# A change to a kernel

A Trainium2 kernel in raw Bass. Each change is traced through the code before it is run; then its result is given, and at the end why.

## The inputs

From the reference program:

~~~python
D_MODEL = 1024
BATCH = 1
SEQ = 256
DEPTH = 1
MEM_LEN = 256
HEAD_DIM = 64
N_HEADS = D_MODEL // HEAD_DIM
N_KV_GROUPS = 4
HEADS_PER_GROUP = N_HEADS // N_KV_GROUPS
CMP_BLOCK = 32
CMP_STRIDE = 16
SEL_BLOCK = 64
SEL_TOP_N = 16
WINDOW = 512
Q_BLOCK = 128
SEL_Q_CHUNK = 16
CONV_CH = D_MODEL
CONV_WIDTH = 31
X_HEADS = 4
X_HEAD_DIM = D_MODEL // X_HEADS
D_FF = int(math.ceil(8 * D_MODEL / 3 / 256)) * 256
REL_BUCKETS = 32
REL_MAX_DIST = 128
EPS = 1e-6
SPLIT_SIZES = (
    2 * CONV_CH,
    N_HEADS * HEAD_DIM,
    N_KV_GROUPS * HEAD_DIM,
    N_KV_GROUPS * HEAD_DIM,
    N_KV_GROUPS * HEAD_DIM,
    N_KV_GROUPS * HEAD_DIM,
    N_KV_GROUPS * HEAD_DIM,
    N_KV_GROUPS * HEAD_DIM,
    3 * N_HEADS,
    D_MODEL,
    D_MODEL,
)
N_IN = sum(SPLIT_SIZES)
SPLIT_POINTS = tuple(int(v) for v in np.cumsum(SPLIT_SIZES)[:-1])
D_MIX = D_MODEL
D_A = D_MIX // 2
D_B = D_MIX - D_A
A_GROUPS = 8
A_GROUP_DIM = D_A // A_GROUPS
CHUNK = 128
B_HEADS = 8
N_KEYS = 128
def setup_inputs(seed=0):
    out = dict(first_inputs(seed))
    for name, value in second_inputs(seed + 1).items():
        if name != "x":
            out[name + "_2"] = value
    return out
def setup_inputs(seed=0):
    import zlib
    import numpy as np
    out = dict(_drawn_inputs(seed))
    spreads = {}
    factors = {'norm_mix_g': 3.104,
     'conv_ln_g': 2.726,
     'norm_x_g': 6.649,
     'ln_v_g_2': 10.55,
     'ln_v_b_2': 9.861,
     'b_spatial_2': 10.412,
     'out_norm_a_g_2': 10.774,
     'out_norm_b_g_2': 10.305,
     'norm2_g_2': 9.936,
     'final_norm_g_2': 8.178,
     'conv_dw_b': 3.234,
     'conv_ln_b': 4.726,
     'norm_ffn_g': 4.305}
    for name, (base, spread) in spreads.items():
        noise = np.random.default_rng([zlib.crc32(name.encode()), seed]).standard_normal(out[name].shape)
        drawn = base * np.exp(spread * noise) if base else spread * noise
        out[name] = __import__('jax').numpy.asarray(drawn.astype(out[name].dtype))
    for name, factor in factors.items():
        out[name] = (out[name] * factor).astype(out[name].dtype)
    return out
~~~

## The kernel

This version passes the check below. Parts that the changes do not touch are left out, as marked.

~~~python
from contextlib import ExitStack
import math
import numpy as np
import concourse.bass as bass
from concourse import mybir
F32 = mybir.dt.float32
F32R = mybir.dt.float32r
U32 = mybir.dt.uint32
ALU = mybir.AluOpType
ACT = mybir.ActivationFunctionType
AX = mybir.AxisListType.X
# ... lines 12 to 18 stand in the diff
EPS = 1e-6
NEG = -1e30
MAX_FLOOR = -1e29
G, R, HD = 4, 4, 64
NH = G * R
CONV_W = 31
CMP_BLOCK, CMP_STRIDE = 32, 16
NCMP = (S - CMP_BLOCK) // CMP_STRIDE + 1
XH, XHD = 4, 256
FC = 22
H2, HD2 = 8, 64
PH, TOPK, NK = 8, 16, 128
NEXP = 128
EARLY = NEXP // 2
TB = 4
BLOCKS = S // TB
STAGES = [("xk", 8), ("xv", 8), ("kc", 2), ("vc", 2), ("uconv", 16), ("q", 8), ("ks", 2), ("kw", 2), ("gates", 1), ("v", 4),
          ("gattn", 8), ("gconv", 8), ("pwout", 16), ("xq", 8), ("xo", 8),
          ("ffn", 3 * FC), ("va", 4), ("q2", 4), ("k2", 4), ("ua", 4), ("v2", 4), ("wout2", 8),
          ("wq2", 2 * PH), ("expert_u", NEXP), ("expert_v", NEXP)]
FIRST, UNITS = {}, 0
HEADS_ALONE = (5, 10, 15)
GATE_UNITS = 16 - len(HEADS_ALONE)
PWOUT = [(0, 0), (0, 1), (0, 2), (1, 0), (0, 3), (1, 1), (0, 4), (1, 2), (0, 5), (1, 3), (0, 6), (1, 4), (0, 7), (1, 5), (1, 6), (1, 7)]
for _name, _n in STAGES:
    FIRST[_name] = UNITS
    UNITS += _n
(G_MIX, G_X, G_FFN, G_FINAL, G_NORM1, G_NORM2, CONV_B, CONV_LNG, CONV_LNB, G_OUT2, G_BOTH) = range(11)
def build(nc, stream, xT_d, memT_d, cols_d, dw_d, onehot_d, relb_d, pos_d, w1_d, w2_d, ident_d, iota_d,
          lnv_d, rope_d, wsT_d, bs_d, lc_d, skT_d, fg_d, out_d):
    ctx = ExitStack()
    with ctx:
        def sb(name, shape, dt=F32):
            return ctx.enter_context(nc.sbuf_tensor(name, shape, dt))
        def sem(name):
            return ctx.enter_context(nc.semaphore(name))
# ... lines 55 to 91 left out
        bias = at(17408, NH, 384)
# ... lines 93 to 100 left out
        cmid = at(32040, 2, G * NCMP)
        posterm = at(32160, 2)
        kcmp = at(32164, 2 * NCMP)
        gates = at(32194, 3, NH, TT)
# ... lines 105 to 109 left out
        onehot = at(6144, 512)
        relb = at(6656, NH)
        brow = at(6688, 512)
# ... lines 113 to 125 left out
        tmpA = at(18432, TT, 512)
        tmpB = at(19456, TT, 512)
        prob2 = at(20480, 2, 512)
        pT2 = at(21504, 8, 512)
        rinv8 = at(13480, 8, 2)
        qq = at(16384, 2 * PH, S)
        eq = at(16384, P, TOPK)
        prod = at(18432, PH, TOPK, TOPK)
        sc = at(20480, TT, 2 * PH, NK)
        cand = at(20480, TT * PH, TOPK, TOPK)
        rest = at(24576, 256)
        val = at(24832, TT, PH, 2, TOPK)
        idx = at(25344, TT, PH, 2, TOPK).bitcast(U32)
        idxf = at(25856, TT, PH, 2, TOPK)
        cval = at(26368, TT * PH, TOPK)
        cidx = at(26624, TT * PH, TOPK).bitcast(U32)
        cpart = at(26880, 2, TT * PH * TOPK).bitcast(U32)
        cpartf = at(27392, 2, TT * PH * TOPK)
        pick = at(27904, 3, TT, PH * TOPK)
        psm = at(28672, TT * PH)
        iota = at(28688, P)
        skT = at(28816, 2, P)
        iota_k = sb("iota_k", [P, P])
        wall = at(0, P, S)
        act_hot = act2[:].rearrange("p a (b i) -> p (a b) i", i=NEXP)
        std_hot = std[:].rearrange("p (b i) -> p b i", i=NEXP)
        row_hot = [[act_hot[:, j, :] for j in range(TB)], [std_hot[:, 0, :], std_hot[:, 1, :], ident[:], ones[:]]]
        fin = at(0, TT, D)
# ... lines 154 to 160 stand in the diff
        unit_done = sem("unit_done")
        bank_free = [sem(f"bank_free{b}") for b in range(8)]
        act_seq, dve_seq, pool_seq = sem("act_seq"), sem("dve_seq"), sem("pool_seq")
        consts_in, const2_in, lnv_in = sem("consts_in"), sem("const2_in"), sem("lnv_in")
        x_in, mem_in = sem("x_in"), [sem("mem_first"), sem("mem_second")]
        onehot_in = sem("onehot_in")
        w1_in = sem("w1_in")
        init = sem("init")
        norm_sq = sem("norm_sq")
        col_sum = sem("col_sum")
        col_std = sem("col_std")
        silu_done = sem("silu_done")
        ffn_prod = sem("ffn_prod")
        norm_sum = sem("norm_sum")
        norm_out = sem("norm_out")
        opnd_hi = sem("opnd_hi")
        opnd_ready = sem("opnd_ready")
# ... lines 178 to 184 stand in the diff
        cmp_o = sem("cmp_o")
        taps = sem("taps")
        scores = sem("scores")
        biased = sem("biased")
        exped = sem("exped")
        scale_ready = sem("scale_ready")
        scaled = sem("scaled")
        probsT = sem("probsT")
        attended = sem("attended")
        conv_sum = sem("conv_sum")
        conv_cent = sem("conv_cent")
        conv_sq = sem("conv_sq")
        csum_done = sem("csum_done")
        csum_seq = sem("csum_seq")
        y_split = sem("y_split")
        wout_bank = sem("wout_bank")
        conv_var = sem("conv_var")
        conv_ln = sem("conv_ln")
        conv_act = sem("conv_act")
        y_ready = sem("y_ready")
        xs = sem("xs")
        xs_max = sem("xs_max")
        xs_rinv = sem("xs_rinv")
        xs_scaled = sem("xs_scaled")
        xpt = sem("xpt")
        xo_done = sem("xo_done")
        xo_ready = sem("xo_ready")
        xo_bank = sem("xo_bank")
# ... lines 213 to 245 left out
        U = FIRST
# ... lines 247 to 255 left out
        def pwout_unit(kind, n):
            return U["pwout"] + PWOUT.index((kind, n))
# ... lines 258 to 262 left out
        def _(sp):
            def load(u, slot, guarded):
                if guarded:
                    sp.wait_ge(lo_ready, u - RING + 1)
                src = stream[u] if isinstance(u, int) else stream[bass.ds(u, 1)].rearrange("a p n -> p (a n)")
# ... lines 268 to 285 left out
        def _(pe):
# ... lines 287 to 303 left out
            def project_cols(u, b, name=None, first=None):
# ... lines 305 to 313 left out
                m.then_inc(unit_done, 1)
# ... lines 315 to 319 left out
            def row_unit(u0, j, b, first=None):
# ... lines 321 to 333 left out
                m.then_inc(unit_done, 1)
# ... lines 335 to 358 left out
            take(2, "brow")
            pe.matmul(bank[2][0:NH, :], relb[0:32], onehot[0:32], start=True, stop=True).then_inc(brow_done, 1)
            pe.wait_ge(init, 2)
            norm(N_MIX)
            project_rows(U["xv"], 0, "xv0")
            project_rows(U["xv"] + 4, 2, "xv1")
            for name in ("kc", "vc", "uconv", "q", "ks", "kw"):
# ... lines 366 to 372 left out
            for l in range(CMP_BLOCK // 2):
                for kv in range(2):
                    m = pe.matmul(bank[kv][kv * HD:(kv + 1) * HD, 0:(G + 1) * NCMP], w1[:, kv, l, :],
                                  z[kv][:, :, 2 * l:2 * l + CMP_STRIDE * (NCMP - 1) + 1:CMP_STRIDE],
# ... lines 377 to 381 left out
            pe.matmul(bank[2][:, 0:G * NCMP], w2[0:HD, 0, :], cmid[0:HD, 0, :], start=True, stop=True).then_inc(cmp_o, 1)
            drained(1)
            take(3, "vcmp")
            for g in range(G):
                m = pe.matmul(bank[3][0:NCMP, g * HD:(g + 1) * HD], cmid[HD:P, 1, g * NCMP:(g + 1) * NCMP], w2[HD:P, 1, 0:HD],
# ... lines 387 to 392 left out
            def nsa_scores(pair):
# ... lines 394 to 401 left out
                for t in range(TT):
                    for hh in (2 * pair, 2 * pair + 1):
                        c, r, g, gp = head(hh)
                        m = pe.matmul(bank[2 * (hh % 2)][:, 384 + t * NCMP:384 + (t + 1) * NCMP], qT[r, c, t * P:(t + 1) * P],
                                      kcmp[r, gp * NCMP:(gp + 1) * NCMP], start=True, stop=True)
                        if t == TT - 1:
                            m.then_inc(scores, 1)
            def nsa_transposes(hh):
                s = hh % 2
                pe.wait_ge(scaled, hh + 1)
                for b in range(2):
# ... lines 413 to 417 left out
                    m = pe.transpose(bank[4 + b][0:NCMP, 384:512], prob[:, s, 768 + b * NCMP:768 + (b + 1) * NCMP], ident[:])
                m.then_inc(probsT, 1)
            def nsa_values(pair):
# ... lines 421 to 434 left out
                for hh in both:
                    c, r, g, gp = head(hh)
                    pe.matmul(o[r, 0:S], vcmp[0:NCMP, gp, r], pT[0:NCMP, hh % 2, :, 384:512], start=False, stop=True,
# ... lines 438 to 441 left out
            for t in range(TT):
                t0 = slice(t * P, (t + 1) * P)
                take(4 + t, ("gates", t))
                for c in range(KC):
                    n0 = slice(c * P, c * P + 3 * NH)
                    o, s = bank[4 + t][:, 0:3 * NH], u % RING
# ... lines 448 to 450 left out
            m.then_inc(unit_done, 1)
# ... lines 452 to 456 left out
            for pair in range(NH // 2):
                nsa_transposes(2 * pair)
                if pair + 1 < NH // 2:
# ... lines 460 to 475 left out
            def rows_out(u, n, xh, xl, name, landed_bank):
# ... lines 477 to 486 left out
                m.then_inc(unit_done, 1)
            for kind, n in PWOUT:
                u = pwout_unit(kind, n)
                if kind == 0:
# ... lines 491 to 556 left out
            def ffn_up(u, slot, b, free, first=None):
# ... lines 558 to 566 left out
                m.then_inc(unit_done, 1)
            def ffn_down(u, slot, f, par, first=False, last=False):
# ... lines 569 to 576 left out
                m.then_inc(unit_done, 1)
# ... lines 578 to 714 left out
            def expert_up(u, slot, b, free, first=None):
# ... lines 716 to 723 left out
                m.then_inc(unit_done, 1)
# ... lines 725 to 759 left out
            def expert_down(u, slot, n, par, last=False):
# ... lines 761 to 763 left out
                    t0 = slice(t * P, (t + 1) * P)
                    for half in range(2):
                        n0 = slice(half * 512, (half + 1) * 512)
                        o = bank[2 * t + half][:, :]
                        pe.matmul(o, h_hi[:, par, t0], w_hi[:, slot, n0], start=False, stop=False, skip_group_check=True)
                        pe.matmul(o, h_hi[:, par, t0], w_lo[:, slot, n0], start=False, stop=False, skip_group_check=True)
                        m = pe.matmul(o, h_lo[:, par, t0], w_hi[:, slot, n0], start=False, stop=last, skip_group_check=True)
                    if last and t == 0:
                        m.then_inc(fin_bank, 1)
                m.then_inc(unit_done, 1)
            u0 = U["expert_v"]
            with pe.Fori(0, NEXP // RING - 1) as i:
                for k in range(RING):
                    expert_down(i * RING + (u0 + k), (u0 + k) % RING, i * RING + k, k % 2)
            for n in range(NEXP - RING, NEXP):
                expert_down(u0 + n, (u0 + n) % RING, n, n % 2, last=n == NEXP - 1)
        @block.gpsimd
        def _(pool):
            pool.wait_ge(mem_in[0], 16)
            pool.dma_start(xT, xT_d).then_inc(x_in, 16)
            pool.dma_start(onehot[0:32], onehot_d).then_inc(onehot_in, 16)
            pool.dma_start(relb[0:32], relb_d).then_inc(onehot_in, 16)
            pool.dma_start(cols[:, 0:10, :], cols_d).then_inc(consts_in, 16)
            pool.dma_start(ident[:], ident_d).then_inc(consts_in, 16)
            pool.dma_start(dw, dw_d).then_inc(consts_in, 16)
            pool.memset(ones[:], 1.0 / D).then_inc(init, 1)
            pool.memset(eps[:], EPS).then_inc(init, 1)
            pool.memset(vconv[:, :, 0:CONV_W - 1], 0.0).then_inc(init, 1)
            for kv in range(2):
# ... lines 793 to 807 stand in the diff
            pool.dma_start(w2[HD:P, 1, 0:HD], w2_d[1]).then_inc(w1_in, 16)
            for kv in range(2):
                pool.dma_start(z[kv][0:HD, G, 0:CMP_BLOCK], pos_d[kv]).then_inc(w1_in, 16)
                pool.dma_start(z[kv][HD:P, G, 0:CMP_BLOCK - 1], pos_d[kv][:, 1:CMP_BLOCK]).then_inc(w1_in, 16)
            for kv, (name, src) in enumerate((("kc", kcT), ("vc", vcT))):
                for j in range(2):
                    emptied(pool, (name, j))
                for odd in range(2):
# ... lines 816 to 823 stand in the diff
            for hh in range(NH):
                s = hh % 2
                pool.wait_ge(scale_ready, hh + 1)
                pool.wait_ge(exped, hh + 1)
                for b in range(3):
                    for t in range(TT):
                        n0, n1 = [(0, P), (P, 384)][t] if b < 2 else (t * NCMP, (t + 1) * NCMP)
# ... lines 831 to 836 stand in the diff
                        if pair == 0:
                            pool.tensor_tensor(csum, cacc[:, 0, :], cacc[:, 1, :], ALU.add).then_inc(csum_seq, 1)
                        else:
                            pool.wait_ge(csum_seq, 2 * pair - 1)
                            pool.tensor_tensor(csum, csum, cacc[:, 2 * pair, :], ALU.add).then_inc(csum_seq, 1)
                            pool.wait_ge(csum_seq, 2 * pair)
                            ins = pool.tensor_tensor(csum, csum, cacc[:, 2 * pair + 1, :], ALU.add)
                            ins.then_inc(csum_seq if pair < 3 else csum_done, 1)
            for h in range(XH):
                pool.wait_ge(xs_rinv, h + 1)
                emptied(pool, ("xs", h))
                for t in range(TT):
                    v = xprob[:, h % 2, t * S:(t + 1) * S]
                    ins = pool.tensor_scalar(v, v, rinv[:, h % 2, t:t + 1], 1.0, ALU.mult, ALU.mult)
                ins.then_inc(xs_scaled, 1)
            pool.wait_ge(norm_sum, 3)
            for dst, src in ((wsT, wsT_d), (rope, rope_d), (bs, bs_d), (lc, lc_d), (skT, skT_d), (iota, iota_d)):
                pool.dma_start(dst, src).then_inc(const2_in, 16)
            for n in range(2):
                pool.dma_start(lnv[:, n, :], lnv_d[n:n + 1, :].to_broadcast([P, 512])).then_inc(lnv_in, 16)
            for t in range(TT):
                emptied(pool, ("route", t))
            for n in range(BLOCKS):
                q = n % 2
                if n >= 2:
                    pool.wait_ge(wall_ps, n - 1)
                for j in range(TB):
                    token = slice(n * TB + j, n * TB + j + 1)
# ... lines 865 to 867 left out
            pool.dma_start(fg, fg_d.to_broadcast([P, D])).then_inc(fg_in, 16)
        @block.scalar
        def _(act):
            rounded, seq = [0], [0]
            def hi(u, slot):
                act.wait_ge(landed[slot], (u - slot) * (16 // RING) + 16)
                if not isinstance(u, int) or u >= RING:
                    act.wait_ge(unit_done, u - RING + 1)
                act.activation(w_hi[:, slot, :], raw[:, slot, :], ACT.Copy).then_inc(hi_ready, 1)
# ... lines 877 to 884 left out
            def from_unit(u):
                hi_to(u + RING)
                act.wait_ge(unit_done, u + 1)
            def copy_cols(name, n, dst, scale=1.0, func=ACT.Copy):
# ... lines 889 to 891 left out
            def copy_rows(name, first, dst, scale=1.0, func=ACT.Copy):
# ... lines 893 to 896 left out
            def norm(k, b=3):
                act.wait_ge(norm_sum, k + 1)
                act.activation(std[:], bank[b][:, 0:S], ACT.Sqrt, bias=eps[:, 0:1]).then_inc(bank_free[b], 1)
            def squares(c):
                act.activation(sq[:, c, :], xT[:, c, :], ACT.Square).then_inc(norm_sq, 1)
            def residual_squares(name):
                for j in range(KC):
                    hi_to(U[name] + j + RING)
                    emptied(act, (name, j))
                    squares(j)
            def scaled_operand(k, gain):
                operand(k, lambda c: xT[:, c, :], lambda c: None, scale=lambda c: cols[:, gain, c:c + 1])
            def operand(k, source, ready, first=0, scale=None):
                hi_to(FIRST_USE[k] + RING - 1)
                act.wait_ge(unit_done, FIRST_USE[k]) if FIRST_USE[k] else None
                for c in range(KC):
                    ready(c)
                    act.activation(a_hi[:, c, :], source(c), ACT.Copy, scale=1.0 if scale is None else scale(c))\
                       .then_inc(opnd_hi, 1)
            def normed_operand(k, n):
                operand(k, lambda c: hf[:, c, :], lambda c: act.wait_ge(norm_out, KC * n + c + 1))
            def row_std(v, n):
                act.wait_ge(stat_ready, n)
                act.activation(v, v, ACT.Sqrt, bias=eps[:, 0:1]).then_inc(stat_std, 1)
            for half in range(2):
                act.wait_ge(mem_in[half], 16)
                for c in range(half * KC // 2, (half + 1) * KC // 2):
                    act.activation(a_hi[:, c, :], hf[:, c, :], ACT.Copy).then_inc(opnd_hi, 1)
                hi_to(half + 1)
            hi_to(RING - 1)
            act.wait_ge(x_in, 16)
            act.activation(sq, xT, ACT.Square).then_inc(norm_sq, 1)
# ... lines 929 to 935 stand in the diff
                copy_rows(f"xv{half}", U["xv"] + 4 * half, [vx[:, t, half * 512:(half + 1) * 512] for t in range(TT)])
            act.wait_ge(consts_in, 48)
            normed_operand(O_MIX, 0)
            for name, dst in (("kc", kcT), ("vc", vcT)):
                for j in range(2):
                    copy_cols(name, j, dst[:, j, :])
            for j in range(KC):
                from_unit(U["uconv"] + 2 * j + 1)
                if j >= 2:
                    emptied(act, ("uconv", 2 * (j - 2)))
                b, _ = filled[("uconv", 2 * j + 1)]
                act.activation(act2[:, j % 2, :], bank[b][:, 0:S], ACT.Sigmoid).then_inc(bank_free[b], 1)
            for j in range(8):
                copy_cols("q", j, qT[:, j, :], scale=HD ** -0.5)
            for name, dst in (("ks", ksT), ("kw", kwT)):
                for j in range(2):
                    copy_cols(name, j, dst[:, j, :])
            for kv in range(2):
                act.wait_ge(cmp_h, kv + 1)
                r = slice(kv * HD, (kv + 1) * HD)
                after(act.activation(posterm[r, kv:kv + 1], bank[kv][r, G * NCMP:G * NCMP + 1], ACT.Copy))
                act.activation(cmid[r, kv, :], bank[kv][r, 0:G * NCMP], ACT.Silu, bias=posterm[r, kv:kv + 1])\
                   .then_inc(bank_free[kv], 1)
            act.wait_ge(cmp_o, 1)
            for odd in range(2):
                r = slice(odd * HD, (odd + 1) * HD)
                k4 = bank[2][r, 0:G * NCMP].rearrange("p (a o n) -> p a o n", a=2, o=2)[:, :, odd, :]
                ins = act.activation(kcmp[r, :].rearrange("p (a n) -> p a n", a=2), k4, ACT.Copy)
            ins.then_inc(bank_free[2], 1)
            act.wait_ge(cmp_o, 2)
            act.activation(vcmp[0:NCMP], bank[3][0:NCMP, 0:2 * P].rearrange("p (a b) -> p a b", a=2), ACT.Copy)\
               .then_inc(bank_free[3], 1)
            def nsa_exp(hh):
                s = hh % 2
                act.wait_ge(biased, hh + 1)
                for b in range(3):
                    for t in range(TT):
                        n0, n1 = [(0, P), (P, 384)][t] if b < 2 else (t * NCMP, (t + 1) * NCMP)
                        v = prob[:, s, 384 * b + n0:384 * b + n1]
                        k = 2 * b + t
                        ins = act.activation(v, v, ACT.Exp, bias=mx[:, s, k:k + 1], accum_out=sums[:, s, k:k + 1])
                ins.then_inc(exped, 1)
            from_unit(U["gates"])
            for t in range(TT):
                b, _ = filled[("gates", t)]
                act.activation(gates[:, :, :, t], bank[b][:, 0:3 * NH].rearrange("p (b h) -> p b h", b=3), ACT.Sigmoid)\
# ... lines 982 to 986 left out
            def gate_copy(n, b=7):
                act.wait_ge(unit_done, U["gattn"] + n + 1)
                dst = gatt[:, n, :] if n < KC else gcon[:, n - KC, :]
                act.activation(dst, bank[b][:, 0:S], ACT.Copy).then_inc(bank_free[b], 1)
            def probs_out(hh):
# ... lines 992 to 995 left out
                for b in range(2):
                    act.activation(pT[:, s, b, :], bank[4 + b][:, :], ACT.Copy).then_inc(bank_free[4 + b], 1)
            for pair in range(NH // 2):
# ... lines 999 to 1004 left out
                if pair + 1 < NH // 2:
# ... lines 1006 to 1008 left out
                if pair + 1 < NH // 2:
# ... lines 1010 to 1025 left out
            act.activation(std[:], bank[1][:, 0:S], ACT.Sqrt, bias=eps[:, 0:1]).then_inc(bank_free[1], 1)
            for c in range(KC):
                act.wait_ge(conv_ln, c + 1)
                act.activation(sq[:, c, :], hf[:, c, :], ACT.Silu, bias=cols[:, CONV_LNB, c:c + 1]).then_inc(conv_act, 1)
# ... lines 1030 to 1035 left out
            for i, (kind, n) in enumerate(PWOUT):
                hi_to(U["pwout"] + i + RING)
                if kind == 1 and n + 2 < KC or i == 1 or i == 2:
                    k = n + 2 if kind == 1 else i - 1
                    act.wait_ge(y_ready, k + 1)
                    if k >= 2:
                        act.wait_ge(unit_done, pwout_unit(1, k - 2) + 1)
                    act.activation(h_hi[:, k % 2, :], hf[:, k, :], ACT.Copy).then_inc(opnd_hi, 1)
            def tail_operand(name, k, gain, released):
                act.wait_ge(unit_done, FIRST_USE[k] - 1)
                for c in range(KC):
                    emptied(act, (name, c // 2))
                    if c == released:
                        act.wait_ge(unit_done, FIRST_USE[k])
                    act.activation(a_hi[:, c, :], xT[:, c, :], ACT.Copy, scale=cols[:, gain, c:c + 1]).then_inc(opnd_hi, 1)
# ... lines 1051 to 1053 left out
            def x_exp(h):
# ... lines 1055 to 1058 left out
                for t in range(TT):
                    ins = act.activation(xprob[:, s, t * S:(t + 1) * S], bank[6][:, t * S:(t + 1) * S], ACT.Exp,
                                         bias=mx[:, s, t:t + 1], accum_out=sums[:, s, t:t + 1])
                ins.then_inc(bank_free[6], 1)
            def x_copy(h):
# ... lines 1064 to 1066 left out
                act.activation(xpT[:, h % 2, :], bank[7][:, :], ACT.Copy).then_inc(bank_free[7], 1)
            def x_hi(h):
                for k in range(2):
# ... lines 1070 to 1072 left out
                    act.activation(dst[:, c, :], bank[(4 if h else 2) + k][:, 0:S], ACT.Copy).then_inc(opnd_hi, 1)
# ... lines 1074 to 1102 left out
            def ffn_hi(par, f):
                act.wait_ge(ffn_prod, f + 1)
                act.activation(h_hi[:, par, :], act2[:, par, :], ACT.Copy).then_inc(hid_hi, 1)
# ... lines 1106 to 1135 left out
            def copy_scaled(name, dst, col, func=ACT.Copy):
# ... lines 1137 to 1146 left out
            def rotated_copies(n):
                for half in range(2):
                    act.wait_ge(qk_t, 2 * n + half + 1)
                    act.activation(qk2T[:, n, 2 * half:2 * half + 2, :].rearrange("p a b -> p (a b)"), bank[6 + half][:, :],
                                   ACT.Copy).then_inc(bank_free[6 + half], 1)
# ... lines 1152 to 1154 left out
            def exp2(h):
                s = h % 2
                act.wait_ge(s2_biased, h + 1)
                for t in range(TT):
                    v = prob2[:, s, t * S:(t + 1) * S]
                    ins = act.activation(v, v, ACT.Exp, bias=mx[:, s, t:t + 1], accum_out=sums[:, s, t:t + 1])
                ins.then_inc(s2_exp, 1)
            def probs_copy(h):
                act.wait_ge(p2t, h + 1)
                act.activation(pT2[:, h, :], bank[5][:, :], ACT.Copy).then_inc(bank_free[5], 1)
            def mix_hi(half):
                for c in range(4 * half, 4 * half + 4):
                    act.wait_ge(mix_t, c + 1)
                    act.activation(a_hi[:, c, :], bank[c][:, 0:S], ACT.Copy, scale=cols[:, G_OUT2, c:c + 1]).then_inc(opnd_hi, 1)
# ... lines 1169 to 1189 left out
            def subkey_copy(hp):
                act.wait_ge(sk_s, hp + 1)
                b, _ = filled[("sk", hp)]
                act.activation(sc[:, :, hp, :], bank[b][:, 0:S].rearrange("p (t k) -> p t k", t=TT), ACT.Copy)\
                   .then_inc(bank_free[b], 1)
            for j in range(2 * PH):
                copy_cols("wq2", j, qq[:, j, :])
                if j == 1:
                    act.wait_ge(col_sum, 2)
                    act.activation(rcol, bank[6][:, 0:2 * TT:2], ACT.Sqrt, bias=eps[:, 0:1]).then_inc(bank_free[6], 1)
# ... lines 1200 to 1205 left out
            def early_gelu(i, k):
                u = u0 + k
                hi(i * RING + (u + 3), (u + 3) % RING)
                act.wait_ge(unit_done, i * RING + (u + 1))
                tile = wall[:, bass.ds(i * RING + k, 1), :].rearrange("p a t -> p (a t)")
# ... lines 1211 to 1217 left out
            for t in range(TT):
                act.wait_ge(route_t, t + 1)
                act.activation(routeT[:, :, t * P:(t + 1) * P], bank[6 + t][:, 0:384].rearrange("p (a b) -> p a b", a=3), ACT.Copy)\
# ... lines 1221 to 1226 left out
            def hidden_hi(n, par):
                act.activation(h_hi[:, par, :], wall[:, bass.ds(n, 1), :].rearrange("p a t -> p (a t)"), ACT.Copy)\
                   .then_inc(ehid_hi, 1)
            for n in range(BLOCKS):
# ... lines 1231 to 1237 left out
                act.wait_ge(unit_done, u0 + n + 1)
# ... lines 1239 to 1242 left out
            def down(i, k):
                n = i * RING + k
                act.wait_ge(unit_done, n + u0)
# ... lines 1246 to 1258 left out
            for n in range(NEXP - RING, NEXP - 1):
                act.wait_ge(unit_done, u0 + n)
# ... lines 1261 to 1270 left out
            def fin_std(t):
                act.wait_ge(stat_ready, TT + 3 + t)
                act.activation(rinv[:, 0, t:t + 1], rinv[:, 0, t:t + 1], ACT.Sqrt, bias=eps[:, 0:1], scale=1.0 / D).then_inc(stat_std, 1)
# ... lines 1274 to 1276 left out
            act.wait_ge(unit_done, UNITS)
# ... lines 1278 to 1280 left out
        def _(dve):
# ... lines 1282 to 1294 left out
            def from_unit(u):
                lo_to(u + RING)
                dve.wait_ge(unit_done, u + 1)
# ... lines 1298 to 1300 left out
            def normed(n, gain, dst):
                rstd(("norm", n))
                for c in range(KC):
                    dve.scalar_tensor_tensor(dst[:, c, :], xT[:, c, :], cols[:, gain, c:c + 1], std[:], ALU.mult, ALU.mult)\
                       .then_inc(norm_out, 1)
            def scaled_rest(k, gain):
                lo_to(FIRST_USE[k] + RING - 1)
                for c in range(KC):
                    dve.wait_ge(opnd_hi, KC * k + c + 1)
                    dve.scalar_tensor_tensor(a_lo[:, c, :], xT[:, c, :], cols[:, gain, c:c + 1], a_hi[:, c, :].bitcast(F32),
                                             ALU.mult, ALU.subtract).then_inc(opnd_ready, 1)
            def operand_rest(k, source):
                lo_to(FIRST_USE[k] + RING - 1)
                h0 = KC * k
                for c in range(KC):
                    dve.wait_ge(opnd_hi, h0 + c + 1)
                    dve.tensor_tensor(a_lo[:, c, :], source(c), a_hi[:, c, :].bitcast(F32), ALU.subtract)\
                       .then_inc(opnd_ready, 1)
            def residual(name):
                for j in range(KC):
                    from_unit(U[name] + j)
                    b, _ = filled[(name, j)]
                    dve.tensor_tensor(xT[:, j, :], bank[b][:, 0:S], xT[:, j, :], ALU.add).then_inc(bank_free[b], 1)
                for j in range(KC):
                    emptied(dve, (name, j))
            for half in range(2):
                for c in range(half * KC // 2, (half + 1) * KC // 2):
                    dve.wait_ge(opnd_hi, c + 1)
                    dve.tensor_tensor(a_lo[:, c, :], hf[:, c, :], a_hi[:, c, :].bitcast(F32), ALU.subtract).then_inc(opnd_ready, 1)
# ... lines 1330 to 1336 stand in the diff
            dve.scalar_tensor_tensor(mean2[:, :, 1], cols[:, G_FINAL, :], 1.0 / D, cols[:, G_FINAL, :], ALU.mult, ALU.mult)
            lo_to(U["xv"] + RING)
            normed(N_MIX, G_MIX, hf)
            operand_rest(O_MIX, lambda c: hf[:, c, :])
            dve.wait_ge(init, 3)
            dve.wait_ge(brow_out, 16)
            def glu(j):
                dve.wait_ge(unit_done, U["uconv"] + 2 * j + 2)
                emptied(dve, ("uconv", 2 * j + 1))
                b, _ = filled[("uconv", 2 * j)]
                dve.tensor_tensor(vconv[:, j, CONV_W - 1:], bank[b][:, 0:S], act2[:, j % 2, :], ALU.mult)\
                   .then_inc(bank_free[b], 1)
                emptied(dve, ("uconv", 2 * j))
            def tap(n):
                pair, k, c = n // (2 * CONV_W), n // 2 % CONV_W, n % 2
                c += 2 * pair
                v, w = vconv[:, c, k:k + S], dw[:, c, k:k + 1]
                if k == 0:
                    ins = dve.tensor_scalar(cacc[:, c, :], v, w, cols[:, CONV_B, c:c + 1], ALU.mult, ALU.add)
                else:
                    dve.wait_ge(taps, n - 1)
                    ins = dve.scalar_tensor_tensor(cacc[:, c, :], v, w, cacc[:, c, :], ALU.mult, ALU.add)
                ins.then_inc(taps, 1)
            tapped = [0]
            def some_taps(count):
                for n in range(tapped[0], min(tapped[0] + count, KC * CONV_W)):
                    tap(n)
                tapped[0] = min(tapped[0] + count, KC * CONV_W)
            for u in range(U["kc"], U["gates"]):
                lo_to(u + RING)
                j = u - U["uconv"] - 2
                if 0 <= j < 2 * KC and j % 2 == 0:
                    glu(j // 2)
                if u >= U["uconv"] + 4:
                    some_taps(3 if u < U["q"] else 4)
# ... lines 1372 to 1377 stand in the diff
                    return dve.tensor_tensor_reduce(out, scored, distances, 1.0, MAX_FLOOR, ALU.add, ALU.max, mx[:, s, n:n + 1])
                for b in (1, 0):
# ... lines 1380 to 1393 stand in the diff
                dve.tensor_scalar(mx[:, s, :], mx[:, s, :], -1.0, None, ALU.mult).then_inc(biased, 1)
            def nsa_scale(hh):
                s = hh % 2
                dve.wait_ge(exped, hh + 1)
                after(dve.tensor_scalar(rinv[:, s, :], sums[:, s, :], 1e-30, None, ALU.max))
                after(dve.reciprocal(rinv[:, s, :], rinv[:, s, :]))
                r3 = rinv[:, s, :].rearrange("p (b t) -> p b t", b=3)
                dve.tensor_tensor(r3, r3, gates[:, :, hh, :], ALU.mult).then_inc(scale_ready, 1)
            def nsa_out(c):
                dve.wait_ge(attended, 2 * c + 2)
                b, _ = filled[("o", c)]
                dve.tensor_copy(qT[:, c, :], bank[b][:, 0:S]).then_inc(bank_free[b], 1)
# ... lines 1406 to 1412 stand in the diff
            lo_to(U["v"] + RING)
            for t in range(TT):
                emptied(dve, ("gates", t))
            nsa_scale(0)
            some_taps(2)
            lo_to(U["v"] + 1 + RING)
            nsa_scale(1)
            for j in range(2, 4):
                some_taps(3)
                lo_to(U["v"] + j + RING)
            for pair in range(NH // 2):
                if pair + 1 < NH // 2:
                    nsa_bias(2 * pair + 2)
                    nsa_bias(2 * pair + 3)
                if gate_unit(2 * pair) is not None:
                    lo_to(U["gattn"] + gate_unit(2 * pair) + RING)
                if pair + 1 < NH // 2:
                    nsa_scale(2 * pair + 2)
                some_taps(6)
                if pair + 1 < NH // 2:
                    nsa_scale(2 * pair + 3)
                nsa_out(pair)
                if gate_unit(2 * pair + 1) is not None:
                    lo_to(U["gattn"] + gate_unit(2 * pair + 1) + RING)
                some_taps(6)
            some_taps(KC * CONV_W)
            dve.wait_ge(conv_sum, 1)
            dve.wait_ge(taps, KC * CONV_W)
# ... lines 1441 to 1454 left out
            def mixed_chunk(j):
                lo_to(pwout_unit(0, j) + RING)
                dve.wait_ge(unit_done, pwout_unit(0, j) + 1)
# ... lines 1458 to 1475 left out
            def add_bank(name, b, landed_bank, units):
                if b < 3:
                    dve.wait_ge(landed_bank, b + 1)
                else:
                    dve.wait_ge(unit_done, units)
# ... lines 1481 to 1554 left out
            def ffn_pre(u, par):
                dve.wait_ge(unit_done, u + 1)
                dve.tensor_tensor(act2[:, par, :], bank[4 + 2 * par][:, 0:S], std[:], ALU.mult)\
                   .then_inc(bank_free[4 + 2 * par], 1)
            def ffn_gate(u, par, f, n):
                dve.wait_ge(unit_done, u + 2)
# ... lines 1561 to 1624 left out
            def rotate(name, rows, t):
                emptied(dve, (name, t))
                x3 = rows[:, t, :].rearrange("p (a b) -> p a b", b=32)
                xh = rows[:, t, :].rearrange("p (h a b) -> p h a b", a=2, b=32)
                ca = tmpA[:, t, :].rearrange("p (h a b) -> p h a b", a=2, b=32)
                sa = tmpB[:, t, :].rearrange("p (h a b) -> p h a b", a=2, b=32)
                for k, dst in enumerate((tmpA, tmpB)):
                    ins = dve.tensor_tensor(dst[:, t, :].rearrange("p (a b) -> p a b", b=32), x3,
                                            rope[:, t, k, :].unsqueeze(1).to_broadcast([P, 16, 32]), ALU.mult)
# ... lines 1634 to 1640 left out
            for name, rows, beside in (("q2", q2, "k2"), ("k2", k2, "ua")):
                lo_to(U[beside] + RING)
                rotate(name, rows, 0)
                lo_to(U[beside] + 1 + RING)
                rotate(name, rows, 1)
# ... lines 1646 to 1751 left out
            for t in range(TT):
                after(dve.tensor_tensor(cand[:, t * PH:(t + 1) * PH, :, :], val[:, t, :, 0, :].unsqueeze(3).to_broadcast([P, PH, TOPK, TOPK]),
                                        val[:, t, :, 1, :].unsqueeze(2).to_broadcast([P, PH, TOPK, TOPK]), ALU.add))
# ... lines 1755 to 1757 left out
            dve.tensor_tensor(pick[:, 2, :, :].rearrange("p t (h k) -> p (t h) k", k=TOPK), cval,
                              cval[:, :, 0:1].to_broadcast([P, TT * PH, TOPK]), ALU.subtract).then_inc(c_sub, 1)
# ... lines 1760 to 1763 left out
            for t in range(TT):
                for k in range(2):
                    early_lo(2)
                    after(dve.tensor_tensor(eq, cpartf[:, k, t * P:(t + 1) * P].unsqueeze(2).to_broadcast([P, P, TOPK]),
                                            iota_k[:, 0:TOPK].unsqueeze(1).to_broadcast([P, P, TOPK]), ALU.is_equal))
                    early_lo(2)
                    after(dve.tensor_tensor(prod, eq.rearrange("p (h k) j -> p h k j", h=PH),
                                            idxf[:, t, :, k, :].unsqueeze(2).to_broadcast([P, PH, TOPK, TOPK]), ALU.mult))
# ... lines 1772 to 1777 left out
            for t in range(TT):
                w3 = pick[:, 2, t, :].rearrange("p (h k) -> p h k", k=TOPK)
                dve.tensor_tensor(w3, w3, psm[:, t * PH:(t + 1) * PH].unsqueeze(2).to_broadcast([P, PH, TOPK]), ALU.mult)\
# ... lines 1781 to 1805 left out
            def hidden_lo(n, par):
                dve.wait_ge(ehid_hi, n + 1)
                dve.tensor_tensor(h_lo[:, par, :], wall[:, bass.ds(n, 1), :].rearrange("p a t -> p (a t)"),
# ... lines 1809 to 1851 left out
def distance_buckets():
    n = np.arange(S)
    nf = np.maximum(n, 1).astype(np.float32)
    large = 16 + (np.log(nf / np.float32(16)) / np.float32(math.log(8)) * np.float32(16)).astype(np.int32)
    return np.where(n < 16, n, np.minimum(large, 31))
def kernel(**inputs):
# ... lines 1858 to 1861 left out
    feats = np.concatenate([np.arange(h * HD, (h + 1) * HD) for h in heads])
    w = a["w_in"][0]
    cut = np.cumsum([2 * D, NH * HD] + [G * HD] * 6 + [3 * NH, D, D])
    wu, wq, wkc, wvc, wks, wvs, wkw, wvw, wg, wgc, wga = np.split(w, cut[:-1], axis=1)
    glu = np.stack([wu[:, :D].reshape(D, KC, P), wu[:, D:].reshape(D, KC, P)], axis=2).reshape(D, 2 * D)
    wg = wg.reshape(D, 3, NH)[:, [1, 2, 0]][:, :, heads].reshape(D, 3 * NH)
    gates = np.concatenate([wg, np.zeros((D, P - 3 * NH), np.float32)], axis=1)
    xkv, fin, fout = a["xkv_w"][0], a["ffn_in_w"][0], a["ffn_out_w"][0]
    F = FC * P
    fa, fb, fd = c_units(fin[:, :F]), c_units(fin[:, F:]), fout.reshape(FC, P, D)
    ffn = [fa[0], fb[0]]
    for f in range(1, FC):
        ffn += [fa[f], fb[f], fd[f - 1]]
    ffn.append(fd[FC - 1])
    pw, wout = c_units(a["conv_pw_w"][0][:, feats]), a["w_out"][0][feats].reshape(KC, P, D)
    w2i = a["w_in_2"][0]
    eu = a["expert_u_2"][0].reshape(NEXP, P, KC, P).transpose(0, 3, 2, 1).reshape(NEXP, P, D)
    ev = a["expert_v_2"][0].reshape(NEXP, P, D)
    stream = np.concatenate([
        c_units(xkv[:, :D]), r_units(xkv[:, D:D + 512]), r_units(xkv[:, D + 512:]), c_units(wkc), c_units(wvc),
        c_units(glu), c_units(wq[:, feats]), c_units(wks), c_units(wkw), c_units(gates),
        r_units(np.concatenate([wvs, wvw], axis=1)), c_units(wga[:, feats]), c_units(wgc[:, feats]),
        np.stack([(pw, wout)[kind][n] for kind, n in PWOUT]), c_units(a["xq_w"][0]), a["xo_w"][0].reshape(KC, P, D),
        np.stack(ffn)] + [r_units(w2i[:, 512 * n:512 * (n + 1)]) for n in (1, 2, 3, 0, 4)] + [
        a["w_out_2"][0].reshape(KC, P, D), c_units(a["w_query_2"][0]), eu, ev])
    cols = np.stack([chunks(v)[:, :, 0] for v in (
        a["norm_mix_g"][0], a["norm_x_g"][0], a["norm_ffn_g"][0], a["final_norm_g"], a["norm1_g_2"][0], a["norm2_g_2"][0],
        a["conv_dw_b"][0], a["conv_ln_g"][0], a["conv_ln_b"][0],
# ... lines 1890 to 1896 stand in the diff
    inv = (1.0 / (np.float32(10000.0) ** (np.arange(0, HD2, 2, dtype=np.float32) / np.float32(HD2)))).astype(np.float32)
    ang = np.arange(S, dtype=np.float32)[:, None] * inv[None, :]
    rope = np.stack([np.cos(ang), np.sin(ang)], axis=1).astype(np.float32).reshape(TT, P, 2, 32).transpose(1, 0, 2, 3)
    host = {
        "stream": stream, "xT": chunks(a["x"][0].T), "memT": chunks(a["mem"][0].T), "cols": cols,
        "dw": chunks(a["conv_dw_w"][0].T), "onehot": onehot, "relb": a["rel_bias"][:, heads],
        "pos": a["cmp_pos"][0].transpose(0, 2, 1), "w1": a["cmp_w1"][0].reshape(2, CMP_BLOCK // 2, P, HD).transpose(0, 2, 1, 3).reshape(2, P, -1), "w2": a["cmp_w2"][0],
        "ident": np.eye(P, dtype=np.float32), "iota": np.tile(np.arange(P, dtype=np.float32), (P, 1)),
        "lnv": np.stack([a["ln_v_g_2"][0], a["ln_v_b_2"][0]]), "rope": rope,
        "wsT": a["w_spatial_2"][0].transpose(2, 0, 1), "bs": a["b_spatial_2"][0].T, "lc": lc,
        "skT": a["sub_keys_2"][0].transpose(2, 0, 1), "fg": a["final_norm_g_2"][None, :],
    }
    nc = bacc.Bacc("TRN2", target_bir_lowering=False, num_devices=1)
    args, arrays = [], {}
    for name, v in host.items():
        arrays[f"in_{name}"] = np.ascontiguousarray(v)
        args.append(nc.dram_tensor(f"in_{name}", v.shape, F32, kind="ExternalInput").ap())
    out = nc.dram_tensor("out_rows", (S, D), F32, kind="ExternalOutput").ap()
    build(nc, *args, out)
    r = run_bass_kernel_spmd(nc, [arrays], core_ids=[0])
    return r.results[0]["out_rows"].reshape(1, S, D)
~~~

## The check

Each version is built for the chip and then run in the instruction-level simulator with its race detector on. The run must end, and the outputs must be finite and agree with the reference within bounds. A version can fail by a data race, a semaphore race, a deadlock, NaN or inf, wrong values, a read of memory that it has not written, or a refusal by the build. The simulator fills memory that was never written with NaN and refuses most reads of bytes that still belong to an earlier tile.

## Change 1, to the kernel above

~~~diff
--- before.py
+++ after.py
@@ -12,7 +12,6 @@
 P = 128
 S = 256
 TT = S // P
-SHIFTS = 16
 D = 1024
 KC = D // P
 RING = 4
@@ -154,7 +153,7 @@
         fsq = at(2048, TT, D)
         fg = hot[:].rearrange("p q t i -> p (q t i)")
         bank = [ctx.enter_context(nc.psum_tensor(f"bank{b}", [P, 512], F32)) for b in range(8)]
-        bias_d = nc.dram_tensor("bias_rows", [NH, SHIFTS, 512], F32, kind="Internal")
+        bias_d = nc.dram_tensor("bias_rows", [NH, 512], F32, kind="Internal")
         landed = [sem(f"unit_landed{s}") for s in range(RING)]
         hi_ready = sem("hi_ready")
         lo_ready = sem("lo_ready")
@@ -178,7 +177,7 @@
         brow_done = sem("brow_done")
         brow_sb = sem("brow_sb")
         brow_out = sem("brow_out")
-        bias_in = sem("bias_in")
+        bias_in = [sem("bias_even_pairs"), sem("bias_odd_pairs")]
         z_in = [sem("kc_shifted"), sem("vc_shifted")]
         gate_sig = sem("gate_sig")
         cmp_h = sem("cmp_h")
@@ -793,15 +792,12 @@
                 pool.memset(z[kv][:, G, :], 0.0).then_inc(pool_seq, 1)
             emptied(pool, "brow")
             pool.wait_ge(brow_sb, 1)
-            pool.dma_start(bias_d.ap(), brow[0:NH].unsqueeze(1).to_broadcast([NH, SHIFTS, 512])).then_inc(brow_out, 16)
+            pool.dma_start(bias_d.ap(), brow[0:NH]).then_inc(brow_out, 16)
             pool.wait_ge(brow_out, 16)
-            def bias_rows(group, after_units):
-                pool.wait_ge(unit_done, after_units)
-                p0 = group * SHIFTS
-                rows = bass.AP(bias_d, P - 1 - p0, [[511, SHIFTS], [SHIFTS * 512, NH], [1, 384]])
-                pool.dma_start(bias[p0:p0 + SHIFTS, :, :], rows).then_inc(bias_in, 16)
-            for group in range(4):
-                bias_rows(group, U["xv"] + 1 + 3 * group)
+            def bias_rows(pair):
+                rows = bass.AP(bias_d, 2 * pair * 512 + 1, [[1, P], [512, 2], [1, 384]])
+                pool.dma_start(bias[:, 2 * pair:2 * pair + 2, :], rows).then_inc(bias_in[pair % 2], 16)
+            bias_rows(0)
             pool.wait_ge(pool_seq, 2)
             pool.dma_start(w2[0:HD, 0, 0:HD], w2_d[0]).then_inc(w1_in, 16)
             pool.dma_start(w2[0:HD, 0, HD:P], w2_d[0]).then_inc(w1_in, 16)
@@ -816,8 +812,7 @@
                     r = slice(odd * HD, (odd + 1) * HD)
                     pool.dma_start(z[kv][0:HD, odd:G:2, :], src[r, :, :]).then_inc(z_in[kv], 16)
                     pool.dma_start(z[kv][HD:P, odd:G:2, 0:S - 1], src[r, :, 1:S]).then_inc(z_in[kv], 16)
-            for group in range(4, P // SHIFTS):
-                bias_rows(group, U["uconv"] + 2 + 3 * (group - 4))
+            bias_rows(1)
             for kv in range(2):
                 pool.wait_ge(unit_done, U["uconv"] + 14 + 3 * kv)
                 pool.dma_start(w1[:, kv, :, :].rearrange("p a b -> p (a b)"), w1_d[kv]).then_inc(w1_in, 16)
@@ -831,6 +826,8 @@
                         v = prob[:, s, 384 * b + n0:384 * b + n1]
                         ins = pool.tensor_scalar(v, v, rinv[:, s, 2 * b + t:2 * b + t + 1], 1.0, ALU.mult, ALU.mult)
                 ins.then_inc(scaled, 1)
+                if s and hh // 2 + 2 < NH // 2:
+                    bias_rows(hh // 2 + 2)
                 for pair, after_head in enumerate((1, 2, 11, NH - 1)):
                     if hh == after_head:
                         pool.wait_ge(taps, 2 * CONV_W * (pair + 1))
@@ -929,7 +926,7 @@
             for j in range(8):
                 copy_cols("xk", j, kx[:, j, :])
             act.wait_ge(brow_done, 1)
-            act.activation(brow[0:NH, 0:S], bank[2][0:NH, 0:S], ACT.Copy).then_inc(bank_free[2], 1)
+            act.activation(brow[0:NH, S:2 * S], bank[2][0:NH, 0:S], ACT.Copy).then_inc(bank_free[2], 1)
             act.wait_ge(init, 2)
             norm(N_MIX)
             for half in range(2):
@@ -1330,7 +1327,7 @@
                 lo_to(half + 1)
             lo_to(RING - 1)
             dve.wait_ge(onehot_in, 32)
-            dve.memset(brow[0:NH, S:2 * S], NEG).then_inc(brow_sb, 1)
+            dve.memset(brow[0:NH, 0:S], NEG).then_inc(brow_sb, 1)
             dve.wait_ge(consts_in, 48)
             dve.tensor_tensor(cols[:, G_BOTH, :], cols[:, G_FINAL, :], cols[:, G_NORM1, :], ALU.mult)
             dve.memset(mean2[:, :, 0], 1.0 / D)
@@ -1372,6 +1369,7 @@
             def nsa_bias(hh):
                 s = hh % 2
                 dve.wait_ge(scores, hh + 1)
+                dve.wait_ge(bias_in[hh // 2 % 2], 16 * (hh // 4 + 1))
                 if hh >= 2:
                     dve.wait_ge(probsT, hh - 1)
                 def with_bias(out, scored, distances, n):
@@ -1380,14 +1378,14 @@
                     for t in range(TT):
                         n0, n1 = ((0, P), (P, 384))[t]
                         ins = with_bias(prob[:, s, 384 * b + n0:384 * b + n1], bank[2 * s + b][:, n0:n1],
-                                        bias[:, hh, P:S] if t == 0 else bias[:, hh, 0:S], 2 * b + t)
+                                        bias[:, hh, S - 1:P - 1:-1] if t == 0 else bias[:, hh, 383:P - 1:-1], 2 * b + t)
                     if b:
                         ins.then_inc(bank_free[2 * s + b], 1)
                 for t in range(TT):
                     j0 = CMP_BLOCK - 1 + P * (1 - t)
                     ins = with_bias(prob[:, s, 768 + t * NCMP:768 + (t + 1) * NCMP],
                                     bank[2 * s][:, 384 + t * NCMP:384 + (t + 1) * NCMP],
-                                    bias[:, hh, j0:j0 + CMP_STRIDE * (NCMP - 1) + 1:CMP_STRIDE], 4 + t)
+                                    bias[:, hh, 383 - j0::-CMP_STRIDE][:, 0:NCMP], 4 + t)
                 ins.then_inc(bank_free[2 * s], 1)
                 for b in (1, 0):
                     emptied(dve, ("s", b, hh))
@@ -1406,7 +1404,6 @@
             some_taps(22)
             lo_to(U["gates"] + RING)
             some_taps(16)
-            dve.wait_ge(bias_in, 16 * (P // SHIFTS))
             nsa_bias(0)
             nsa_bias(1)
             some_taps(18)
@@ -1890,7 +1887,7 @@
         np.concatenate([a["out_norm_a_g_2"][0], a["out_norm_b_g_2"][0]]))], axis=1)
     onehot = np.zeros((32, 512), np.float32)
     m = np.arange(S)
-    onehot[distance_buckets()[S - 1 - m], m] = 1.0
+    onehot[distance_buckets(), m] = 1.0
     q, k = np.arange(S)[:, None], np.arange(S)[None, :]
     seen = (np.abs(q - k) <= 64).astype(int) + ((q - k) % 4 == 0) + ((q - k) % 16 == 0)
     lc = np.where(seen > 0, np.log(np.maximum(seen, 1)), NEG).astype(np.float32).reshape(TT, P, S).transpose(1, 0, 2)
~~~

### Trace

1. The diff, hunk by hunk.
 - SHIFTS goes.
 - `bias_d` shrinks from [16,16,512] to [16,512].
 - `bias_in` becomes two semaphores, for even and odd pairs.
 - Pool writes `brow` to DRAM once. `bias_rows(pair)` loads two heads, `unit_done` waits go, and `bias_rows(0)` comes early.
 - `bias_rows(1)` replaces groups 4 to 7.
 - `bias_rows(hh // 2 + 2)` is issued after odd heads in the scaling loop.
 - ACT copies bank 2 into `brow[0:NH, S:2*S]`, and DVE memsets `brow[0:NH, 0:S]`.
 - `nsa_bias` waits on the pair's semaphore and reads `bias` backwards. The single wait for 128 goes.
 - `onehot` is indexed by distance directly.

2. Values in `brow`. The host sets `onehot[distance_buckets(), m] = 1.0` for m 0..255, so bank 2 column d holds the relative bias of distance d. ACT puts it at `brow[256+d]`, and columns 0..255 are NEG. The two writers touch disjoint columns. Pool waits `brow_sb` for DVE and `emptied(pool, "brow")` for ACT's release of bank 2, as before. Both halves are therefore written before the store.

3. Values in `bias`. The source is `2*pair*512 + 1` with [[1,128],[512,2],[1,384]], so bias[p,h,j] = brow[h, 1+p+j], and its distance is p+j-255. For pair 0 the first element is 1. For pair 7 the last is 14*512+1+127+512+383 = 8191, and the tensor has 8192. No overrun occurs. The destination [128,2,384] keeps partitions in dim 0. Overlapping rows are only in the source, which the Trainium skill's page "DMA: Bandwidth & Descriptors" permits.

4. Window reads. For t = 0, `S-1:P-1:-1` is 255..128, 128 elements, with j = 255-k, giving distance p-k. For t = 1, `383:P-1:-1` is 383..128, 256 elements, giving 128+p-k. The old form gave 128+p-j with j = 128+k and j = k, which is the same. The smallest t = 0 distance, -127, reads brow[129], which is NEG.

5. Compressed reads. NCMP = (256-32)/16+1 = 15. For t = 0, j0 = 159, start 224, step -16: 224..0, exactly 15 elements. For t = 1, j0 = 31, start 352: 23 elements, cut to 15, the last at 128. The new index is 383 minus the old index in every case, so distances match. All shapes agree with the scores.

6. Are reversed operands legal? The output and PSUM score keep their form; only the SBUF bias has a negative step. "Advanced Engine Details and Errata" in the Trainium skill names unit step +1 or -1 for a VectorE mode, so a negative step exists in the encoding. The strided -16 is within the same signed step. The source of the slicing helper is not printed; nothing printed refuses it.

7. Semaphore counts. Pairs 0, 2, 4, 6 raise the even semaphore to 16, 32, 48, 64; odd pairs do the same on the other. `16 * (hh // 4 + 1)` gives 16 for heads 0..3, 32 for 4..7, 64 for 12..15. Could two loads of one parity be in flight together, so that partial increments mix? Pair 2 is issued after Pool's head 1, which waits `exped` 2. That follows `biased` 2, and DVE waited for pair 0 before it. Pair 4 follows head 5, whose exp follows DVE's wait for 32. Pair 7 follows head 11, past the wait for pair 5. Each parity has one load in flight.

8. Could it deadlock? DVE needs pair k in its loop trip k-1. Pool issues it after head 2k-3, whose `nsa_scale` lies in trip k-3 or earlier. For pair 2 that is head 1, scaled before the loop; for pair 7 it is head 11, in trip 4, needed in trip 6. The taps waits between: head 1 needs 62 and head 2 needs 124. DVE has issued 36+48+22+16+18+2+3+3 = 148 before the loop. Head 11 needs 186, and trips add 12 each: 148+60 = 208 after trip 4. The load for pair 7 also stands before that wait. No cycle appears.

9. Lost waits before `bias_rows(0)`. The old first group waited `unit_done` 9. Now what covers SBUF 17408..18175, heads 0 and 1? Pool passes `emptied(pool, "brow")`, and ACT's brow copy stands after all eight `xk` copies, so units 0..7 are done. What remains is PE's `norm(N_MIX)` and the first `xv` unit, which stand after the brow matmul. A view dead after the norm, such as `sq`, would be exposed only if it lay in 17408..18175. Its placement is in left-out lines. The `xv` operands were still read when old group 0 was written at 9, so those do not overlap bias. No printed line shows a conflict.

10. The same removal touches the `w2` loads, which formerly came after `unit_done` 18 and now follow `pool_seq` 2 and `brow_out` alone. The position of `w2` is also left out. The `z` row G loads go into bytes Pool memset at the start, and that row was already reserved, so they need no later unit. `w1` keeps its waits at `uconv`+14 and +17. `bias_rows(1)` follows `emptied` for kc and vc, hence units 16..19.

11. DRAM and lifetime. `bias_d` is read only after Pool's `brow_out` wait, kept in place, and DVE keeps its `brow_out` wait too. Late loads for pairs 2..7 write columns 18944..23551, which earlier held all heads from before NSA until their reads. No other owner could have used them in that span in the passing code. Each load is awaited by its own `nsa_bias`, so none lands after NSA ends.

12. Weighing. Indices, signs, counts and progress all close. The riskiest new access is the early `bias_rows(0)` write together with the early `w2` loads; ACT's eight `xk` copies before the brow release order nearly all earlier work, and only a hidden overlap with the norm's or the first units' buffers would give a data race. On the printed lines the forecast is a pass, with that race as the main alternative.

Verdict before the run: it passes the check (chance of passing: 66 in 100).

### Result

The version passed the check.

## Why change 1 passed

A near version failed with a semaphore race:

~~~text
SemaphoreRace: DVE (I-9238) waits for semaphore $139 bias_in >= 48, which can be met by Pool (I-6141) (incremented it to 48) and also by Pool (I-6165) (incremented it to 64): on hardware the wait may pass after either.
~~~

From that version to this one:

~~~diff
--- before.py
+++ after.py
@@ -178,5 +178,5 @@
         brow_sb = sem("brow_sb")
         brow_out = sem("brow_out")
-        bias_in = sem("bias_in")
+        bias_in = [sem("bias_even_pairs"), sem("bias_odd_pairs")]
         z_in = [sem("kc_shifted"), sem("vc_shifted")]
         gate_sig = sem("gate_sig")
@@ -797,5 +797,5 @@
             def bias_rows(pair):
                 rows = bass.AP(bias_d, 2 * pair * 512 + 1, [[1, P], [512, 2], [1, 384]])
-                pool.dma_start(bias[:, 2 * pair:2 * pair + 2, :], rows).then_inc(bias_in, 16)
+                pool.dma_start(bias[:, 2 * pair:2 * pair + 2, :], rows).then_inc(bias_in[pair % 2], 16)
             bias_rows(0)
             pool.wait_ge(pool_seq, 2)
@@ -1370,5 +1370,5 @@
                 s = hh % 2
                 dve.wait_ge(scores, hh + 1)
-                dve.wait_ge(bias_in, 16 * (hh // 2 + 1))
+                dve.wait_ge(bias_in[hh // 2 % 2], 16 * (hh // 4 + 1))
                 if hh >= 2:
                     dve.wait_ge(probsT, hh - 1)
~~~

The easiest place to break was the completion count of the bias loads. Pool issues pair 3's load after head 3. That head needs `scale_ready` 4, which DVE reaches in loop trip 0, while DVE's wait for pair 2 stands in `nsa_bias(4)`, in trip 1. So the loads of pairs 2 and 3 can be in flight together.

With one `bias_in`, the near version's wait for 48 could be met by the increment to 48 or by the one to 64. The message names exactly those two Pool increments. Pool issues the loads in the order of the pairs and each adds 16, so they are the loads of pairs 2 and 3. The rule comes from the message and from the Trainium skill's page "DMA: Bandwidth & Descriptors": two DMAs in flight on one semaphore can fill each other's count.

`.then_inc(bias_in[pair % 2], 16)` with `dve.wait_ge(bias_in[hh // 2 % 2], 16 * (hh // 4 + 1))` closes it. Pair 4, the next even load, follows head 5; `nsa_scale(5)` follows `nsa_bias(4)`, which waited for even 32. Pair 3 follows head 3, whose bias step came after the wait for odd 16. The reversed slices give 128, 256 and 15 elements at the same distances as before. Behaviour on a chip: not run.

The trace in hindsight. The forecast was right. Step 7 decided it: each parity has one load in flight. It did not spell out pairs 3, 5 and 6, which close in the same way.

Step 10 is loose in "`brow_out` alone": the store that raises `brow_out` itself stands behind `emptied(pool, "brow")` and `brow_sb`, so the `w2` loads follow those too. Step 11 is false in "which earlier held all heads": columns 18944..23551 held heads 4..15 only.

Steps 9 and 10 left buffer placement open on left-out lines, and step 6 left the legality of reversed operands partly to inference. The pass settles these for the build and the simulator. The tap total of 148, then 208 after trip 4, recounts correctly.

To carry over. When one up-front wait for DMA loads becomes a wait per load, check whether a later load can be issued both before the consumer has waited for the earlier one on that semaphore and before the earlier one has completed. With alternating semaphores, trace load k+2 back to the wait for load k or to the completion of load k.
